# A change to a kernel

A Trainium2 kernel in raw Bass. Each change is traced through the code before it is run; then its result is given, and at the end why.

## The inputs

From the reference program:

~~~python
D_MODEL = 1024
BATCH = 1
SEQ = 256
DEPTH = 2
CTX_LEN = 256
GRID_W = 64
EPS = 1e-6
A_HEADS = 4
A_QK = 128
A_V = 256
A_WIDTH = A_HEADS * A_V
A_CHUNK = 64
F_BIAS_LO = 3.0
F_BIAS_HI = 6.0
B_HEADS = 8
B_QK = 64
B_V = 128
B_WIDTH = B_HEADS * B_V
B_QBLOCK = 128
ROPE_AXIS_DIM = B_QK // 2
ROPE_THETA = 10000.0
C_GROUPS = 4
C_GROUP_DIM = 256
C_WIDTH = C_GROUPS * C_GROUP_DIM
N_BRANCH = 3
COL_SIZES = (
    A_HEADS * A_QK, A_HEADS * A_QK, A_WIDTH, 4 * A_HEADS, A_WIDTH, A_WIDTH,
    B_HEADS * 2 * B_QK, B_HEADS * 2 * B_QK, B_WIDTH, B_WIDTH,
    C_WIDTH, C_WIDTH,
    N_BRANCH * D_MODEL,
)
D_IN = 2 * A_HEADS * A_QK + 3 * A_WIDTH + 4 * A_HEADS + 4 * B_HEADS * B_QK + 2 * B_WIDTH + 2 * C_WIDTH + N_BRANCH * D_MODEL
HEAD_DIM = 64
MEM_LEN = 256
Q_BLOCK = 128
NEG = -1e30
A_HEADS_2 = 8
A_KV_HEADS = 2
B_KV_HEADS = 2
B_WINDOW = 128
C_HEADS = 8
C_Q_RANK = 256
C_KV_RANK = 128
C_NOPE = 64
C_ROPE = 32
C_V = 64
D_HEADS = 8
D_WIN_R = 8
D_WIN_C = 16
X_HEADS = 4
def setup_inputs(seed=0):
    out = dict(first_inputs(seed))
    for name, value in second_inputs(seed + 1).items():
        if name != "x":
            out[name + "_2"] = value
    return out
def setup_inputs(seed=0):
    import zlib
    import numpy as np
    out = dict(_drawn_inputs(seed))
    spreads = {}
    factors = {'norm_w': 7.103,
     'a_norm_w': 8.0,
     'q_norm_w': 8.0,
     'k_norm_w': 8.0,
     'lambda_q1': 6.69,
     'lambda_k1': 5.162,
     'lambda_q2': 5.05,
     'lambda_k2': 6.487,
     'subln_w': 8.0,
     'g_mix_2': 3.146,
     'g_qa_2': 8.0,
     'g_ka_2': 8.0,
     'sink_b_2': 64.0,
     'g_cq_2': 8.0,
     'g_ckv_2': 8.0,
     'rpb_d_2': 4.803,
     'g_xq_2': 7.324,
     'g_mem_2': 4.435,
     'g_ffn_2': 3.16}
    for name, (base, spread) in spreads.items():
        noise = np.random.default_rng([zlib.crc32(name.encode()), seed]).standard_normal(out[name].shape)
        drawn = base * np.exp(spread * noise) if base else spread * noise
        out[name] = jnp.asarray(drawn.astype(out[name].dtype))
    for name, factor in factors.items():
        out[name] = (out[name] * factor).astype(out[name].dtype)
    return out
~~~

## The kernel

This version passes the check below. Parts that the changes do not touch are left out, as marked.

~~~python
import math
from contextlib import ExitStack
import numpy as np
import concourse.bass as bass
from concourse import mybir
F32 = mybir.dt.float32
F32R = mybir.dt.float32r
I32 = mybir.dt.int32
ALU = mybir.AluOpType
ACT = mybir.ActivationFunctionType
AX = mybir.AxisListType.X
EPS = 1e-6
# ... lines 13 to 140 left out
class Signal:
    def __init__(self, name, sem):
        self.name, self.sem, self.n, self.at = name, sem, 0, {}
    def mark(self, *events, by=1):
        self.n += by
        for event in events:
            self.at[event] = self.n
        return self.sem, by
# ... lines 149 to 151 left out
class Lane:
    def __init__(self, x, real):
        self.x, self.real, self.seen = x, real, {}
    def wait_ge(self, signal, *events):
        if not self.real:
            return
        v = max(signal.at[event] for event in events)
        if self.seen.get(signal.name, 0) < v:
            self.seen[signal.name] = v
            self.x.wait_ge(signal.sem, v)
    def wait_own(self, signal):
        if self.real and signal.n and self.seen.get(signal.name, 0) < signal.n:
            self.seen[signal.name] = signal.n
            self.x.wait_ge(signal.sem, signal.n)
def program(nc, wpk, xin, memt, vec, tabs, tabs2, rpb, out):
# ... lines 167 to 178 left out
    with ctx:
        def sb(name, shape, dt=F32):
            return ctx.enter_context(nc.sbuf_tensor(name, shape, dt))
        def signal(name):
            return Signal(name, ctx.enter_context(nc.semaphore(name)))
# ... lines 184 to 186 left out
        Y = sb("Y", [128, 8, 512])
# ... lines 188 to 195 left out
        wtab = sb("wtab", [128, 512])
        colC = sb("colC", [128, 64])
        colS = sb("colS", [128, 64])
        small = sb("small", [128, 64])
        ada = sb("ada", [128, 2, 24, 2])
# ... lines 201 to 207 stand in the diff
        act_step = signal("act_step")
        lo_split = signal("lo_split")
        dve_step = signal("dve_step")
        pool_step = signal("pool_step")
        raw_in = [signal(f"raw_in{i}") for i in range(NRAW)]
        first_in = [signal(f"first_in{i}") for i in range(NFIRST)]
        consts_in, rest_in, x_in, mem_in, memory_out, neg_out, bias_out, bias_in, result_out = (
            signal(n) for n in ("consts_in", "rest_in", "x_in", "mem_in", "memory_out", "neg_out", "bias_out", "bias_in", "result_out"))
# ... lines 216 to 221 left out
        ident, o1024, o64, o128, o256, one = (tab(n) for n in (128, 1, 2, 1, 4, 4))
# ... lines 223 to 238 left out
        def bank(b):
            return PS[:, b]
# ... lines 241 to 245 left out
        Yf = Y[:].rearrange("p k t -> p (k t)")
        first_slots = [TM[:, 2048 + 2048 * i:4096 + 2048 * i] for i in range(4)] + [Yf[:, 2048 * i:2048 * i + 2048] for i in range(2)]
# ... lines 248 to 291 left out
        a_dirs = (a_f, a_b)
        a_g, a_z, a_h, a_rr = tm(6148, [2, 512]), tm(7172, [2, 512]), tm(8196, [4, 256]), tm(8196, [2, 512])
        a_gt = TMG[:, 0:512]
        dirs = (slice(0, 4), slice(32, 36))
        a_i = [a_gt[p] for p in dirs]
        a_fg = [a_z[p, 0] for p in dirs]
        a_zero = [a_z[p, 1] for p in dirs]
        a_c = [rows[p] for p in dirs]
        a_m = [a_g[p, 0] for p in dirs]
        a_r = [a_rr[p, 1] for p in dirs]
        a_bs = [a_rr[p, 0] for p in dirs]
        a_cc = colC[:, 0:32]
        a_cm = colC[:, 32:64].rearrange("p (j h) -> p j h", h=4)
        a_spans = ({0: (), 1: ((0, 128),), 2: ((0, 256),), 3: ((0, 384),)},
                   {0: ((128, 256),), 1: (), 2: ((0, 256), (384, 512)), 3: ((0, 256),)})
        a_valid = ({i: (0, 128 * i + 128) for i in range(4)}, {0: (0, 256), 1: (128, 256), 2: (0, 512), 3: (0, 512)})
        a_masks = (mb, mf)
        a_diagonals = [TM[:, o:o + 2560].rearrange("p (i c) -> p i c", c=640)[:, :, 0:128] for o in (2052, 4100)]
        a_w = (a_b[:, 0, 0:256], a_f[:, 1, 0:256], a_b[:, 2], a_f[:, 3])
# ... lines 311 to 316 stand in the diff
            o = (0, 256, 512, 1024)[i]
            return Yf[:, o:o + a_keys(i)]
        def a_out_bank(l, i):
            if l:
                return bank(i)[:, 0:256]
# ... lines 322 to 324 left out
        def a_col(d, i, h):
            return a_cc[:, 16 * d + 4 * i + h:16 * d + 4 * i + h + 1]
# ... lines 327 to 392 left out
        rs2x2 = rs2.unsqueeze(1).to_broadcast([128, 2, 256])
# ... lines 394 to 446 left out
        def tensor_program(P):
            free = {}
            def mm(o, l, r, start=True, stop=True):
                return P.x.matmul(o, l, r, start=start, stop=stop)
            def turned(o, i):
                p = i.shape[0]
                return P.x.transpose(o, i, ident[0:p, 0:p])
            def keep(n, b):
                for _ in range(n):
                    mm(bank(b)[:, 0:128], ident, ident)
            def mm3(o, lh, ll, rh, rl, start, stop):
                mm(o, lh, rh, start, False)
                mm(o, lh, rl, False, False)
                return mm(o, ll, rh, False, stop)
# ... lines 461 to 473 left out
            def proj_halves(o, u, c0, hl, ready, k0, kn, *events, start=True, stop=True):
                w, v = weights(u)
                for k in range(kn):
                    split_done(u, k)
                    P.wait_ge(*ready(k0 + k))
                    mm(o, w[:, k, c0:c0 + 128], hl[2][:, :, k0 + k], start and k == 0, False)
                    t = mm(o[:, 0:256], v[:, k, c0:c0 + 128], hl[0][:, k0 + k], False, stop and k == kn - 1)
# ... lines 481 to 490 left out
            def sums(b, sqs, n, ocol, g, at_, *events):
                for i in range(n // 128):
                    for k, sq in enumerate(sqs):
                        t = mm(bank(b)[:, at_ + g * i:at_ + g * i + g], sq[:, 128 * i:128 * i + 128], ocol,
                               k == 0, k == len(sqs) - 1)
                t.then_inc(*pe_step.mark(*events))
            def spread(b, y, n, g, at_, *events):
                m = 128 // g
                for i in range(n // 128):
                    c = y[:, at_ + g * i:at_ + g * i + g]
                    for q in range(g):
                        t = mm(bank(b)[m * q:m * q + m, 128 * i:128 * i + 128], c[:, q:q + 1].to_broadcast([128, m]), ident)
                t.then_inc(*pe_step.mark(*events))
            def ada_unit(q):
# ... lines 505 to 518 left out
                for k in range(8):
                    j = 32 * (k % 4)
                    t = mm(bank(ada_bank(q))[j:j + 32, 0:256], scv[:, k], w[:, k, 0:256], k < 4, k >= 4)
# ... lines 522 to 532 left out
            def lam(l):
# ... lines 534 to 536 left out
                mm(bank(6)[:, 0:2], one[0:64, 0:1].to_broadcast([64, 128]), small[0:64, 0:2]).then_inc(*pe_step.mark(("lam", l)))
            def rstd_sums(l):
# ... lines 539 to 542 left out
                else:
                    for k in (0, 7):
                        if k:
                            P.wait_ge(act_step, ("square", 1, 7))
                        for i in range(4):
                            t = mm(bank(2 + i)[:, 0:1], squares[1][k][:, 128 * i:128 * i + 128], o1024[:, 0:1], k == 0, k == 7)
# ... lines 549 to 574 left out
            def branch_a(l):
# ... lines 576 to 620 left out
                def columns():
                    P.wait_ge(dve_step, ("a_rc", l))
                    for d in range(2):
                        for j in range(4):
                            for q, src in enumerate((a_r[d], a_m[d])):
                                t = P.x.transpose(bank(7 - d)[:, 16 * q + 4 * j:16 * q + 4 * j + 4], src[:, 128 * j:128 * j + 128],
                                                  ident[dirs[d], dirs[d]])
# ... lines 628 to 646 left out
                def outs(h):
                    P.wait_ge(act_step, ("a_v", l, h, 1))
                    for i in range(i0, 4):
                        P.wait_ge(act_step, ("a_wt", l, h, i))
                        last = a_keys(i) // 128 - 1
                        for j in range(last + 1):
                            t = mm(a_out_bank(l, i), a_wt(i)[:, 128 * j:128 * j + 128], a_v[:, j], j == 0, j == last)
                        if l:
                            t.then_inc(*pe_step.mark(("a_out", l, h, i)))
# ... lines 656 to 666 stand in the diff
                    else:
                        P.wait_ge(act_step, ("a_cm", l))
                    for i in range(i0, 4):
                        n = a_keys(i)
                        mm(bank(4 + i)[:, 0:n], a_qk[:, 0, 128 * i:128 * i + 128], a_qk[:, 1, 0:n]).then_inc(
# ... lines 672 to 699 left out
            def outputs_turned(l, h):
                i0 = 2 * l
                P.wait_ge(act_step, ("a_hn", l, h))
# ... lines 703 to 708 left out
            def merge(l, br, last):
# ... lines 710 to 718 left out
                def value(u, c, j, *events):
                    if j >= 2:
                        P.wait_ge(dve_step, ("m_value", l, br, j - 2))
                    elif br == "a":
                        P.wait_ge(act_step, ("a_hn", l, 3))
# ... lines 724 to 810 left out
            def slot_b(l, n):
# ... lines 812 to 819 left out
                if pj := B_SCORES[l].get(n):
# ... lines 821 to 826 left out
                    for m in range(2):
                        t = mm(bank(2 + m)[:, 0:nk], b_qt[a][64 * m:64 * m + 64, 0, 128 * t_:128 * t_ + 128],
# ... lines 829 to 838 left out
                if pj := B_VALUES[l].get(n):
# ... lines 840 to 845 left out
                    for kb in range(nk // 128):
                        t = mm(bank(5)[:, 128 * i:128 * i + 128], b_wt[pj[1] % 2][:, 128 * kb:128 * kb + 128], b_v[pj[0] % 2][:, kb, a],
                               kb == 0, kb == nk // 128 - 1)
                    t.then_inc(*pe_step.mark(("b_pv", l, *pj)))
            def branch_b(l):
# ... lines 851 to 853 left out
                P.wait_ge(rest_in, "all")
# ... lines 855 to 858 left out
                if l == 0:
                    for t_ in range(2):
                        for c, cols in enumerate((ident, perm1)):
                            mm(bank(6)[:, 128 * c + 64 * t_:128 * c + 64 * t_ + 64], rope1[0:64, c, 128 * t_:128 * t_ + 128],
                               by_half(cols[0:64, 0:64]))
                for c in range(2):
                    t = mm(bank(6)[:, 256 + 64 * c:320 + 64 * c], vcol(("qnw", "knw")[c] + str(l))[0:64].to_broadcast([64, 128]),
                           by_half(ident[0:64, 0:64]))
# ... lines 867 to 902 left out
            def branch_c(l):
# ... lines 904 to 907 left out
                def output(g):
                    P.wait_ge(act_step, ("c_uc", l, g, 0))
                    P.wait_ge(dve_step, ("c_uc", l, g, 1))
                    for kc in range(2):
# ... lines 912 to 914 left out
                        for s in seqs:
                            for a, z, col in ((0, 129, 0), (129, 256, 256)):
                                for c in range(2):
                                    t = mm(bank(6 + kc)[:, 256 * s + a:256 * s + z], CS[:, c, col + 128 * kc:col + 128 * kc + 128],
                                           c_uc[:, c, s, a:z], c == 0, c == 1)
                        t.then_inc(*pe_step.mark(("c_f2", l, g, kc)))
                for g in range(4):
# ... lines 922 to 941 left out
                    for c in range(2):
# ... lines 943 to 946 left out
                        for s in seqs:
                            for t_ in range(2):
                                t = mm(bank(2 + c)[:, 256 * s:256 * s + 256], c_u[:, 2 * s + t_, 128 * c:128 * c + 128], CS[:, t_, 512:768],
# ... lines 950 to 952 left out
            def project_out(l):
                t0, N = lay(l)
                def merged_ready(k):
                    return dve_step, ("merged", l, k)
# ... lines 957 to 1122 left out
            def self_attention():
                hm = normed("gmix0")
                P.wait_ge(consts_in, "second")
# ... lines 1126 to 1199 left out
            def latent_attention():
# ... lines 1201 to 1211 left out
                for k in range(8):
                    for n_, (a_, b_) in enumerate(((w, GB[0]), (w, GB[1]), (v, GB[0]))):
                        t = mm(bank(0)[0:32, 0:256], a_[:, k, 128:160], b_[:, k, 0:256], k == 0 and n_ == 0, k == 7 and n_ == 2)
# ... lines 1215 to 1218 left out
                for i in range(4):
# ... lines 1220 to 1229 left out
                    if i == 1:
                        P.wait_ge(dve_step, "kr")
                        mm(bank(7)[64:96, 0:256], permc[64:96, 64:96], kr[64:96, 0]).then_inc(*pe_step.mark("kr_rot"))
# ... lines 1233 to 1264 left out
                for i in range(2):
                    wv = lambda z: z[:, 0].rearrange("p (h c) -> p h c", c=128)[:, :, 64:128]
                    P.wait_ge(act_step, ("kc", 2 + i))
                    for n_, (a_, b_) in enumerate(((CKV[0], w), (CKV[0], v), (CKV[1], w))):
                        t = mm(bank(i), a_[:, 0, 128 * i:128 * i + 128], wv(b_), n_ == 0, n_ == 2)
# ... lines 1270 to 1292 left out
            def second_block(l):
# ... lines 1294 to 1313 left out
                def need(h):
                    P.wait_ge(act_step, ("xq", l, h // 2))
                    if l:
                        P.wait_ge(mem_in, "projected")
# ... lines 1318 to 1326 left out
                for j in range(22):
# ... lines 1328 to 1332 left out
                    if j == 0:
# ... lines 1334 to 1336 left out
                        for k in range(8):
                            split_done(u, k)
                            P.wait_ge(*normed(f"gffn{l}")(k))
                            for c in range(2):
                                o = gu_banks(0)[:, c]
                                mm(o, w[:, k, 128 * c:128 * c + 128], GB[2][:, :, k], k == 0, False)
                                t = mm(o[:, 0:256], v[:, k, 128 * c:128 * c + 128], GB[0][:, k], False, k == 7)
# ... lines 1344 to 1359 left out
            P.wait_ge(consts_in, "first")
# ... lines 1361 to 1395 left out
            for k in (0, 7):
# ... lines 1397 to 1400 left out
                for i in range(2):
                    t = mm(bank(6)[:, i:i + 1], sqs[k][:, 128 * i:128 * i + 128], o1024[:, 0:1], k == 0 and i == 0, k == 7 and i == 1)
# ... lines 1403 to 1405 left out
        def scalar_program(A):
            def act(o, i, f, *events, **kw):
                return A.x.activation(o, i, f, **kw).then_inc(*act_step.mark(*events))
# ... lines 1409 to 1424 left out
            def exp_table():
                act(small[:, 56:57], one[:, 0:1], ACT.Exp)
# ... lines 1427 to 1438 left out
            def head_chunks(i):
# ... lines 1440 to 1442 left out
                for c, tg in GROUPS:
                    act(xs[:, k, tg:tg + 256], xs[:, k, tg:tg + 256], ACT.Identity, ("h", 0, k), scale=s1[:, k, c:c + 1], bias=ada[:, 0, k, c:c + 1])
# ... lines 1445 to 1448 left out
            def lam(l):
                if l:
                    A.wait_ge(dve_step, ("lam", l - 1))
                A.wait_ge(pe_step, ("lam", l))
                act(small[:, 2:4], bank(6)[:, 0:2], ACT.Exp, ("lam", l))
# ... lines 1454 to 1459 stand in the diff
                def keys(h):
                    A.wait_ge(projected, ("a_k", l, h))
                    act(a_qk[:, 1], bank(1), ACT.Copy, ("a_k", l, h), scale=128.0 ** -0.5)
                    used("a_qk", 4 * l + h)
                def v_half(h, b):
# ... lines 1465 to 1476 left out
                act(a_gt, bank(2), ACT.Identity, ("a_gt", l), bias=vcol(f"bif{l}"))
# ... lines 1478 to 1482 left out
                act(a_g[:, 0], a_g[:, 0], ACT.Exp, scale=-1.0)
                A.wait_own(act_step)
                act(a_g[:, 0], a_g[:, 0], ACT.Ln, ("a_ln", l), bias=1.0)
                if l == 0:
                    queries(0)
# ... lines 1488 to 1493 stand in the diff
                        act(a_cm[:, 4 * d:4 * d + 4, :], bank(7 - d)[:, 16:32].rearrange("p (j h) -> p j h", h=4), ACT.Exp,
                            ("a_cm", l), scale=-1.0)
                if l == 0:
                    columns()
                else:
# ... lines 1499 to 1501 left out
                    for c in range(2):
                        A.wait_ge(projected, ("a_o", l, h, c))
                        if h:
                            A.wait_ge(dve_step, ("a_y", l, h - 1, 1))
                        act(a_g[:, c, 0:N], bank(c)[:, 0:N], ACT.Tanh, ("a_o", l, h, c), scale=0.5)
# ... lines 1507 to 1512 stand in the diff
                    elif l:
                        A.wait_ge(dve_step, ("merged", l - 1, 7))
                    else:
                        A.wait_ge(neg_out, "all")
                    if l == 0:
                        A.wait_ge(pe_step, ("a_turned", l, h, 1))
                        act(Yf[:, 0:512], bank(4), ACT.Copy, ("a_wt", l, h, 0), ("a_wt", l, h, 1))
# ... lines 1520 to 1527 left out
                        act(a_h[:, i], a_out_bank(l, i), ACT.Square, ("a_sq", l, h), scale=0.5, accum_out=colS[:, 24 + i:25 + i])
                def scaled(h):
                    A.wait_ge(dve_step, ("a_root", l, h))
                    for i in range(t0 // 128, 4):
                        act(a_h[:, i], a_out_bank(l, i), ACT.Copy, ("a_hn", l, h), scale=colS[:, 28 + i:29 + i])
# ... lines 1533 to 1549 stand in the diff
                    for c in range(2):
                        A.wait_ge(projected, ("a_z", l, h, c))
                        if h:
                            A.wait_ge(dve_step, ("YB", l, "a", 2 * h - 2))
                        act(a_z[:, c, 0:N], bank(c)[:, 0:N], ACT.Tanh, ("a_zt", l, h, c), scale=0.5)
# ... lines 1555 to 1581 left out
                    if l:
                        A.wait_ge(mem_in, "all")
# ... lines 1584 to 1592 left out
            def merge(l, br, last):
# ... lines 1594 to 1605 left out
                def merged(ks):
                    for k in ks:
                        A.wait_ge(projected, ("m_gate", l, br, 7))
                        A.wait_ge(pool_step, ("m_sum", l, br, k))
                        act(H[0][:, k, t0:512], Y[:, k, t0:512], ACT.Copy, ("merged", l, k))
                for j in range(8):
# ... lines 1612 to 1621 left out
                    if j == 7 and br == "c":
                        merged(range(8))
# ... lines 1624 to 1645 left out
            def slot_b(l, n, chunk=None):
# ... lines 1647 to 1662 left out
                if pj := B_SCORES[l].get(n):
# ... lines 1664 to 1669 left out
                    for m in range(2):
                        act(b_p[:, m, 0:nk], bank(2 + m)[:, 0:nk], ACT.Exp, ("b_exp", l, *pj), bias=colS[:, 34 + m:35 + m],
# ... lines 1672 to 1811 left out
            def head_tokens():
                A.wait_ge(mem_in, "head")
# ... lines 1814 to 1829 left out
            def heads(stage, n_heads, masked, scale, sink, between):
                def first(h):
# ... lines 1832 to 1835 left out
                    for qt in range(2):
                        act(P_[:, qt], s[:, qt], ACT.Exp, (stage, "exp", h), bias=nb[:, qt:qt + 1],
                            scale=1.0 if masked(h) else scale(h, qt), accum_out=sm_[:, qt:qt + 1])
                    if sink(h) is not None and h % 2:
                        A.wait_ge(dve_step, (stage, "sink_arg", h))
                        act(sink_pair(h - 1), sink_pair(h - 1), ACT.Exp, (stage, "sink", h))
# ... lines 1842 to 1896 left out
            def self_attention():
# ... lines 1898 to 1914 left out
                def between(s):
# ... lines 1916 to 1919 left out
                    if s == 1:
                        A.wait_ge(consts_in, "second")
# ... lines 1922 to 1935 left out
            def latent_attention():
# ... lines 1937 to 1943 left out
                for i in range(4):
# ... lines 1945 to 1950 left out
                    if i == 3:
# ... lines 1952 to 1955 left out
                        act(KC[64:96], kr[64:96].to_broadcast([32, 8, 256]), ACT.Copy, "kc")
# ... lines 1957 to 2034 left out
            A.wait_ge(consts_in, "first")
# ... lines 2036 to 2040 left out
            for k in range(8):
                A.wait_ge(x_in, "all")
# ... lines 2043 to 2045 left out
            for l in range(2):
# ... lines 2047 to 2068 left out
                else:
                    for k in range(8):
                        A.wait_ge(dve_step, ("x", 1, k))
                        for c, tg in GROUPS:
                            act(H[0][:, k, tg:tg + 256], xs[:, k, tg:tg + 256], ACT.Identity, ("H", 1, k), bias=ada[:, 1, k, c:c + 1])
# ... lines 2074 to 2083 left out
        def vector_program(D):
# ... lines 2085 to 2090 left out
            def stt(o, a, s, b, op0, op1, *events):
                return D.x.scalar_tensor_tensor(out=o, in0=a, scalar=s, in1=b, op0=op0, op1=op1).then_inc(*dve_step.mark(*events))
# ... lines 2093 to 2115 left out
            def root(y, t, ss, *events, more=None, eps=0.0):
# ... lines 2117 to 2129 left out
                stt(t, t, -0.5 * 0.375, v, ALU.mult, ALU.mult)
                D.wait_own(dve_step)
                stt(y, t, 1.5 * 0.375, y, ALU.add, ALU.mult)
# ... lines 2133 to 2135 left out
                stt(t, t, 64 / 9, v, ALU.mult, ALU.mult)
                D.wait_own(dve_step)
                stt(t, t, -10 / 3, t, ALU.add, ALU.mult)
                D.wait_own(dve_step)
                stt(y, t, 5.0, y, ALU.add, ALU.mult, *events)
            def accumulated(total, square, first, *events):
                if first:
                    stt(total, total, EPS * 1024 / 128, square, ALU.add, ALU.add, *events)
# ... lines 2144 to 2168 left out
            def ada_turn(q):
# ... lines 2170 to 2174 left out
                tt(ada[:, l, 2 * j:2 * j + 2, :], group_sums, vcol(f"bada{l}", 2 * j, 2).unsqueeze(2).to_broadcast([128, 2, 2]), ALU.add, ("ada", q))
# ... lines 2176 to 2180 left out
            def scales(l):
                D.wait_own(dve_step)
                for c in range(2):
                    stt(s1[:, :, c], ada[:, l, 8:16, c], 1.0, vcol(f"norm{l}", 0, 8), ALU.add, ALU.mult, ("s1", l))
            def modulated1():
                D.wait_ge(pe_step, ("rstd", 1))
                for k in range(9):
# ... lines 2188 to 2192 left out
                    if k:
                        D.wait_ge(act_step, ("H", 1, k - 1))
                        for c, tg in GROUPS:
                            stt(H[1][:, k - 1, tg:tg + 256], xs[:, k - 1, tg:tg + 256], ada[:, 1, k - 1, c:c + 1],
                                H[0][:, k - 1, tg:tg + 256], ALU.add, ALU.subtract, ("H", 1, k - 1))
            def head_scales(i):
                D.wait_own(dve_step)
                stt(s1[:, 2 * i:2 * i + 2], ada[:, 0, 8 + 2 * i:10 + 2 * i], 1.0, vcol("norm0", 2 * i, 2).unsqueeze(2).to_broadcast([128, 2, 2]),
# ... lines 2201 to 2209 left out
            def branch_a(l):
# ... lines 2211 to 2217 left out
                stt(a_g[:, 1], a_gt, 0.0, a_g[:, 0], ALU.min, ALU.subtract)
# ... lines 2219 to 2231 left out
                for d in range(2):
                    tt(a_r[d], a_bs[d], a_m[d], ALU.subtract)
                    tt(a_c[d], a_i[d], a_bs[d], ALU.subtract, ("a_rc", l))
# ... lines 2235 to 2241 left out
                for d in range(2):
                    cp(a_cc[:, 16 * d:16 * d + 16], bank(7 - d)[:, 0:16], ("a_cc", l))
                D.wait_ge(rest_in, "all")
                D.wait_own(dve_step)
                D.x.memset(a_b[:, 3, 256:384], 0.0).then_inc(*dve_step.mark())
# ... lines 2247 to 2257 stand in the diff
                    elif l:
                        used_part("a_v", 4, 1)
                    if h == 0:
                        used("a_o", 4 * l)
                    for d in range(2):
                        for i in range(i0, 4):
                            a, z = a_valid[d][i]
                            D.wait_ge(pe_step, ("a_s", l, h, i))
                            D.wait_ge(act_step, ("a_ex", l, h, d, i))
                            D.x.tensor_tensor_reduce(out=a_dirs[d][:, i, a:z], in0=bank(4 + i)[:, a:z], in1=a_dirs[d][:, i, a:z], scale=1.0,
# ... lines 2268 to 2270 left out
                    stt(den, den, -1.0, den, ALU.mult, ALU.max)
# ... lines 2272 to 2280 left out
                    for i in range(i0, 4):
                        d = i % 2
                        a, z = a_valid[d][i]
                        stt(a_w[i][:, a:z], a_dirs[d][:, i, a:z], a_den[:, d, i:i + 1], a_w[i][:, a:z], ALU.mult, ALU.add, ("a_w", l, h, i))
                    if h:
                        used("a_o", 4 * l + h)
                    for c in range(2):
                        D.wait_ge(act_step, ("a_zt", l, h, c))
                        stt(a_z[:, c, 0:N], a_z[:, c, 0:N], 1.0, bank(c)[:, 0:N], ALU.add, ALU.mult, ("a_z", l, h, c))
                    D.wait_own(dve_step)
                    stt(a_g[:, :, 0:N], a_g[:, :, 0:N], 1.0, a_z[:, :, 0:N], ALU.add, ALU.mult)
# ... lines 2292 to 2309 left out
            def outputs(l, h):
                t0, N = lay(l)
                for c in range(2):
                    D.wait_ge(pe_step, ("a_yt", l, h, c))
                    stt(a_z[:, c, 0:N], bank(4 + c)[:, 0:N], vcol(f"anw{l}", 2 * h + c), a_g[:, c, 0:N], ALU.mult, ALU.mult, ("a_y", l, h, c))
# ... lines 2315 to 2318 left out
            def merge(l, br):
                t0, N = lay(l)
                def value(j):
# ... lines 2322 to 2324 left out
                    if br == "a":
                        if l == 0 and j == 0:
                            D.wait_ge(neg_out, "all")
                        stt(Y[:, j, t0:512], sg, 1.0, bank(2 + j % 2)[:, 0:N], ALU.add, ALU.mult, ("m_value", l, br, j))
                    else:
                        tt(sg, bank(2 + j % 2)[:, 0:N], sg, ALU.mult, ("m_value", l, br, j))
                def merged(ks):
                    for k in ks:
                        D.wait_ge(act_step, ("merged", l, k))
                        tt(H[1][:, k, t0:512], Y[:, k, t0:512], H[0][:, k, t0:512], ALU.subtract, ("merged", l, k))
                if br == "a":
                    outputs(l, 3)
                for j in range(8):
                    if j:
                        value(j - 1)
                    if br == "c" and j == 7:
                        merged(range(6))
# ... lines 2342 to 2354 left out
                    if br == "c" and j == 7:
                        merged((6, 7))
                    used("m_" + br, 8 * l + j)
            def merge_b(l):
# ... lines 2359 to 2364 left out
                def value(j):
# ... lines 2366 to 2368 left out
                    stt(sg, sg, 1.0, bank(value_bank(j))[:, 0:N], ALU.add, ALU.mult, ("m_value", l, "b", j))
# ... lines 2370 to 2385 left out
            def slot_b(l, n, chunk=None, unit=()):
                t0, N = lay(l)
                st = colS
                def shares(p, j):
# ... lines 2390 to 2393 left out
                    stt(st[:, 39:40], st[:, 38:39], small[:, 10 + l:11 + l], st[:, 36:37], ALU.mult, ALU.mult)
                    stt(colC[:, i:i + 1], st[:, 36:37], EPS, st[:, 36:37], ALU.mult, ALU.mult)
                    D.wait_own(dve_step)
                    stt(b_p[:, 0, 0:nk], b_p[:, 1, 0:nk], st[:, 39:40], b_p[:, 0, 0:nk], ALU.mult, ALU.add, ("b_w", l, p, j))
# ... lines 2398 to 2405 left out
                if pg := B_OUT[l].get(n):
                    heads_, events = b_out(l, *pg)
                    D.wait_ge(act_step, events[0])
                    stt(YB[1][:, heads_, t0:512], bank(6).rearrange("p (h t) -> p h t", h=1 + l), small[:, 34 + l:35 + l],
# ... lines 2410 to 2416 left out
                if pg := B_DONE[l].get(n):
# ... lines 2418 to 2422 left out
                    for i in range(4):
                        a, t_, nk = b_tile(l, 4 * g + i)
                        stt(b_yt[k][:, i], b_yt[k][:, i], small[:, 40 + i:41 + i], b_z[p % 2][:, t_, a], ALU.mult, ALU.mult, ("b_yo", l, p, g))
            def chunk_b(l, n):
                p, kind, t_ = b_chunk(l, n)
                i, i0 = t_ // 2, l
                if t_ % 2:
                    src = bank(b_bank(l, kind, i))
                    if kind in "qk":
# ... lines 2432 to 2437 left out
                        if i:
# ... lines 2439 to 2441 left out
                            for x in range(z0 // 8, 2):
                                tt(qn[x], wide(bank(b_bank(l, kind, x))), colS[:, 8 * x:8 * x + 8].unsqueeze(2).to_broadcast([128, 8, 64]),
                                   ALU.mult, ("b_norm", l, p, kind, x))
                    elif kind == "z":
                        zt = b_z[p % 2][:, 2 * i:2 * i + 2].rearrange("p t a d -> p (t a d)")
                        D.wait_ge(act_step, ("b_zt", l, p, i))
                        stt(zt, zt, 1.0, src, ALU.add, ALU.mult, ("b_z", l, p, i))
# ... lines 2449 to 2491 left out
            def project_out(l):
# ... lines 2493 to 2495 left out
                for j in range(4):
                    for h in range(2):
                        k = 2 * j + h
                        D.wait_ge(projected, ("w_out", l, k))
                        for c, tg in GROUPS:
                            if tg >= t0:
                                stt(X[:, k, tg:tg + 256], bank(out_bank(l, j, h))[:, tg - t0:tg - t0 + 256], ada[:, l, 16 + k, c:c + 1],
# ... lines 2503 to 2531 left out
            def memory_low(k):
                D.wait_ge(act_step, ("mem_hi", k))
                stt(M2[1][:, k], MT[:, k], vcol("gmem0", k), M2[0][:, k], ALU.mult, ALU.subtract, ("mem_low", k))
            def head_tokens():
                for k in range(8):
# ... lines 2537 to 2539 left out
                    stt(MEM_HL[1][:, k], MEM[:, k], vcol("gmem1", k), MEM_HL[0][:, k], ALU.mult, ALU.subtract, ("head_low", k))
# ... lines 2541 to 2550 left out
            def head_keys(j):
                D.wait_ge(projected, ("mem_k", j))
                D.wait_ge(act_step, "mem_rs")
                tt(MEM[:, 2 * j:2 * j + 2], v2(j), mem_rs.unsqueeze(1).to_broadcast([128, 2, 256]), ALU.mult, ("mem_k", j))
            def low(name, k):
                if NORMED[name] is not None:
                    D.wait_ge(act_step, (name, "hi", k))
                    D.wait_own(dve_step)
                    stt(NORMED[name][1][:, k], X2[:, k], vcol(name, k), NORMED[name][0][:, k], ALU.mult, ALU.subtract, (name, k))
# ... lines 2560 to 2567 left out
            def heads(stage, n_heads, scale, mask, sink, between=None):
                def first(h):
# ... lines 2570 to 2574 left out
                    if mask(h) is not None:
                        if h >= 4:
                            D.wait_ge(pe_step, (stage, "wt", h - 4))
                        stt(P_, Sv, scale(h), mask(h), ALU.mult, ALU.add, (stage, "masked", h))
# ... lines 2579 to 2694 left out
            def self_attention():
                D.wait_ge(consts_in, "second")
# ... lines 2697 to 2747 left out
            def latent_attention():
# ... lines 2749 to 2799 left out
                D.wait_ge(bias_in, "all")
# ... lines 2801 to 2870 left out
            D.wait_ge(consts_in, "first")
# ... lines 2872 to 2913 left out
            for k in range(0, 8, 2):
                tt(n_x[:, k:k + 2], X2[:, k:k + 2], bank(6)[:, 0:256].unsqueeze(1).to_broadcast([128, 2, 256]), ALU.mult, ("out", k + 1))
        def pool_program(G):
# ... lines 2917 to 2935 left out
            def branch_b(l):
                G.wait_ge(rest_in, "all")
# ... lines 2938 to 2949 left out
                for n in range(1, B_BASE[l] + 1):
                    p, kind, t_ = b_chunk(l, n - 1)
                    if kind in "qk" and t_ == 3:
                        c = "qk".index(kind)
                        ones = lambda x, m: x.unsqueeze(1).to_broadcast([128, m, 64])
# ... lines 2955 to 2960 left out
                        for t in range(2):
                            x = b_qn[c][:, 2 + t].rearrange("p (g s d) -> p g s d", g=4, s=2)
                            m2 = b_m2[:, t].rearrange("p (g s d) -> p g s d", g=4, s=2)
                            sines = b_tab[:, c, 1, t].rearrange("p (s d) -> p s d", s=2).unsqueeze(1).to_broadcast([128, 4, 2, 32])
# ... lines 2965 to 2994 left out
            def second_block(l):
                if l == 0:
                    G.wait_ge(consts_in, "second")
# ... lines 2998 to 3030 left out
        def sync_program(S):
            def load(u):
                if u in early:
# ... lines 3034 to 3037 left out
                    S.x.dma_start(first_slots[f], wpk[u]).then_inc(*first_in[f].mark(u, by=16))
# ... lines 3039 to 3045 left out
                S.x.dma_start(raw[:, ring_slot(u), 0:words[u]], wpk[u, :, 0:words[u]]).then_inc(*raw_in[ring_slot(u)].mark(u, by=16))
            def bias(i):
                if i < 8:
                    S.x.dma_start(bass.AP(tensor=scratch.tensor, offset=scratch.offset + 8 * 4096 + 64 * i,
                                          ap=[[4097, 49], [512, 8], [1, 16]]),
                                  bass.AP(tensor=rpb.tensor, offset=rpb.offset + (i + 3) * 31 + 7,
                                          ap=[[0, 49], [465, 8], [1, 16]])).then_inc(*bias_out.mark("all", by=16))
                else:
                    c = i - 8 if i < 16 else i + 41
                    c0 = 0 if c < 8 else 48
                    S.x.dma_start(scratch[c, :, :, c0:c0 + 16], rpb[:, 3:11, c0 - c + 15:c0 - c + 31]).then_inc(
                        *bias_out.mark("all", by=16))
            heads_of_a, pairs_of_b = ([u for u, unit in enumerate(units) if unit[0][:2] == x] for x in ("a_", "b_"))
            bias_after = (heads_of_a[4:16] + pairs_of_b[:12])[:23]
            S.x.dma_start(V[:], vec).then_inc(*consts_in.mark(by=16))
            S.x.dma_start(ident, tabs[:, 0:128]).then_inc(*consts_in.mark("first", by=16))
            S.x.dma_start(MEM, memt.rearrange("(k p) t -> p k t", p=128)).then_inc(*mem_in.mark("head", by=16))
            for u in range(len(units)):
                load(u)
                if u == place["mem_k", 1]:
                    S.x.dma_start(X[:], xin.rearrange("(k p) t -> p k t", p=128)).then_inc(*x_in.mark("all", by=16))
                if u == place["a_v", 0]:
# ... lines 3068 to 3070 left out
                    S.x.dma_start(memory_d, MEM).then_inc(*memory_out.mark("all", by=16))
                    S.wait_ge(memory_out, "all")
                    S.x.dma_start(T[:, 140:140 + NT1 - 768], tabs[:, 768:NT1]).then_inc(*rest_in.mark("all", by=16))
                if u == place["a_o", 0]:
                    S.wait_ge(pool_step, "neg")
                    S.x.dma_start(scratch.rearrange("c h r k -> c (h r k)"), Y[0:64].rearrange("p a b -> p (a b)")).then_inc(
                        *neg_out.mark("all", by=16))
                if u in bias_after:
                    S.wait_ge(neg_out, "all")
                    bias(bias_after.index(u))
                if u == place["a_qk", 5]:
                    S.wait_ge(dve_step, ("H", 1, 7))
                    S.x.dma_start(MT, memt.rearrange("(k p) t -> p k t", p=128)).then_inc(*mem_in.mark("all", by=16))
                if u == place["ab_q", 0]:
                    S.wait_ge(dve_step, ("mem_low", 7))
                    S.x.dma_start(X[:, :, 0:256], memory_d).then_inc(*mem_in.mark("projected", by=16))
                if u == place["w_out", 4] + 2:
                    S.wait_ge(projected, ("w_out", 1, 0))
                    S.x.dma_start(T[:, 140:140 + NT2], tabs2).then_inc(*consts_in.mark("second", by=16))
                if u == place["ab_out", 1]:
                    S.wait_ge(dve_step, ("merged", 1, 7))
                    S.wait_ge(act_step, ("merged", 1, 7))
                    S.wait_ge(bias_out, "all")
                    for qt in range(2):
                        for i in range(2):
                            rr = 2 * qt + i
                            S.x.dma_start(BB[64 * i:64 * i + 64, qt], scratch[:, :, 4 - rr:8 - rr, :]).then_inc(*bias_in.mark("all", by=16))
            for k in range(0, 8, 2):
                S.wait_ge(dve_step, ("out", k + 1))
                S.x.dma_start(out.rearrange("(k p) t -> p k t", p=128)[:, k:k + 2], n_x[:, k:k + 2]).then_inc(*result_out.mark("all", by=16))
# ... lines 3101 to 3107 stand in the diff
            for f in programs:
                f(Lane(Rehearsal(), False))
        for s in signals:
            s.n = 0
        block = ctx.enter_context(nc.Block())
# ... lines 3113 to 3163 left out
        P = np.zeros((128, 128))
# ... lines 3165 to 3188 left out
def kernel(**inputs):
# ... lines 3190 to 3205 left out
    for u, (tag, kind, k0, kn, parts) in enumerate(units):
# ... lines 3207 to 3243 left out
    args = [nc.dram_tensor(f"in_{n}", a.shape, F32, kind="ExternalInput").ap() for n, a in arrays.items()]
    out = nc.dram_tensor("out_0", (1024, 256), F32, kind="ExternalOutput").ap()
# ... lines 3246 to 3248 left out
~~~

## The check

Each version is built for the chip and then run in the instruction-level simulator with its race detector on. The run must end, and the outputs must be finite and agree with the reference within bounds. A version can fail by a data race, a semaphore race, a deadlock, NaN or inf, wrong values, a read of memory that it has not written, or a refusal by the build. The simulator fills memory that was never written with NaN and refuses most reads of bytes that still belong to an earlier tile.

## Change 1, to the kernel above

~~~diff
--- before.py
+++ after.py
@@ -201,7 +201,9 @@
         s1 = sb("s1", [128, 8, 2])
         sc = sb("sc", [128, 256])
         scratch = nc.dram_tensor("bias_d", (64, 8, 8, 64), F32, kind="Internal").ap()
+        factors_d = nc.dram_tensor("factors_d", (2, 4, 512), F32, kind="Internal").ap()
         memory_d = nc.dram_tensor("memory_d", (128, 8, 256), F32, kind="Internal").ap()
+        factors_out, factors_in = signal("factors_out"), [signal(f"factors_in{i}") for i in range(2)]
         projected = signal("projected")
         pe_step = signal("pe_step")
         hi_split = signal("hi_split")
@@ -311,6 +313,9 @@
         a_den = colS[:, 8:16].rearrange("p (d i) -> p d i", d=2)
         def a_keys(i):
             return 256 if i < 2 else 512
+        def a_factor(d, h):
+            o = 1536 + 1024 * (h % 2) + 512 * d
+            return Yf[:, o:o + 512] if h else bank(2 + d)
         def a_turn_bank(i):
             return bank(4)[:, 256 * i:256 * i + 256] if i < 2 else bank(4 + i)
         def a_wt(i):
@@ -656,11 +661,10 @@
                         elif i % 2:
                             t.then_inc(*pe_step.mark(("a_out", l, h, i - 1), ("a_out", l, h, i)))
                 for h in range(4):
-                    if h:
-                        P.wait_ge(act_step, ("a_hn", l, h - 1))
-                    for d in range(2):
-                        t = mm(bank(2 + d), ident[dirs[d], 32 * d + h:32 * d + h + 1].to_broadcast([4, 128]), a_c[d])
-                    t.then_inc(*pe_step.mark(("a_pick", l, h)))
+                    for d in range(0 if h else 2):
+                        t = mm(bank(2 + d), ident[dirs[d], 32 * d:32 * d + 1].to_broadcast([4, 128]), a_c[d])
+                    if h == 0:
+                        t.then_inc(*pe_step.mark(("a_pick", l, 0)))
                     P.wait_ge(act_step, ("a_k", l, h))
                     if h:
                         P.wait_ge(dve_step, ("a_y", l, h - 1, 1))
@@ -1454,6 +1458,21 @@
             def branch_a(l):
                 t0, N = lay(l)
                 act(small[:, 57:58], one[:, 0:1], ACT.Ln)
+                def factors_stored():
+                    A.wait_ge(dve_step, ("a_rc", l))
+                    for d in range(2):
+                        A.x.dma_start(factors_d[d], a_c[d]).then_inc(*factors_out.mark(("all", l), by=16))
+                def factors_spread(h):
+                    if h == 1:
+                        A.wait_ge(factors_out, ("all", l))
+                        if l:
+                            A.wait_ge(dve_step, ("merged", l - 1, 7))
+                        else:
+                            A.wait_ge(neg_out, "all")
+                    if h == 3:
+                        A.wait_own(act_step)
+                    for d in range(2):
+                        A.x.dma_start(a_factor(d, h), factors_d[d, h:h + 1].to_broadcast([128, 512])).then_inc(*factors_in[h % 2].mark((l, h), by=16))
                 def queries(h):
                     A.wait_ge(projected, ("a_q", l, h))
                     act(a_qk[:, 0, t0:512], bank(0)[:, 0:N], ACT.Copy, ("a_q", l, h))
@@ -1488,6 +1507,7 @@
                     keys(0)
                 v_half(0, 0)
                 v_half(0, 1)
+                factors_stored()
                 def columns():
                     A.wait_ge(dve_step, ("a_cc", l))
                     for d in range(2):
@@ -1507,6 +1527,8 @@
                 if l:
                     columns()
                 o_gate(0)
+                factors_spread(1)
+                factors_spread(2)
                 def turned_weights(h):
                     if h:
                         A.wait_ge(pe_step, ("a_out", l, h - 1, 3))
@@ -1533,17 +1555,21 @@
                 for h in range(4):
                     if h == 0:
                         used("a_o", 4 * l)
-                    A.wait_ge(pe_step, ("a_pick", l, h))
-                    A.wait_ge(dve_step, ("a_cc", l))
                     if h:
+                        A.wait_ge(factors_in[h % 2], (l, h))
                         A.wait_ge(pe_step, ("a_turned", l, h - 1, 3))
+                    else:
+                        A.wait_ge(pe_step, ("a_pick", l, 0))
+                        A.wait_ge(dve_step, ("a_cc", l))
                     for d in range(2):
                         A.wait_ge(dve_step, ("a_diag", l, h, d))
                         for i in range(t0 // 128, 4):
                             for a, z in a_spans[d][i]:
-                                act(a_dirs[d][:, i, a:z], bank(2 + d)[:, a:z], ACT.Exp, ("a_ex", l, h, d, i), bias=a_col(d, i, h))
+                                act(a_dirs[d][:, i, a:z], a_factor(d, h)[:, a:z], ACT.Exp, ("a_ex", l, h, d, i), bias=a_col(d, i, h))
                         x = a_diagonals[d][:, t0 // 128:4]
                         act(x, x, ACT.Exp, *[("a_ex", l, h, d, i) for i in range(t0 // 128, 4)])
+                    if h == 1:
+                        factors_spread(3)
                     if h:
                         o_gate(h)
                         used("a_o", 4 * l + h)
@@ -2247,11 +2273,13 @@
                 for h in range(4):
                     if h:
                         D.wait_ge(pe_step, ("a_turned", l, h - 1, 3))
-                    D.wait_ge(pe_step, ("a_pick", l, h))
+                        D.wait_ge(factors_in[h % 2], (l, h))
+                    else:
+                        D.wait_ge(pe_step, ("a_pick", l, 0))
                     for d in range(2):
                         for i in range(i0, 4):
                             a0 = 128 * i
-                            stt(a_dirs[d][:, i, a0:a0 + 128], bank(2 + d)[:, a0:a0 + 128], a_col(d, i, h), a_masks[d],
+                            stt(a_dirs[d][:, i, a0:a0 + 128], a_factor(d, h)[:, a0:a0 + 128], a_col(d, i, h), a_masks[d],
                                 ALU.add, ALU.add, ("a_diag", l, h, d))
                     if l and h:
                         used("a_v", 4 + h)
@@ -3101,7 +3129,7 @@
             S.wait_ge(result_out, "all")
         programs = (tensor_program, scalar_program, vector_program, pool_program, sync_program)
         signals = [projected, pe_step, hi_split, act_step, lo_split, dve_step, pool_step, *raw_in, *first_in,
-                   consts_in, rest_in, x_in, mem_in, memory_out, neg_out, bias_out, bias_in, result_out]
+                   consts_in, rest_in, x_in, mem_in, memory_out, neg_out, bias_out, bias_in, result_out, factors_out, *factors_in]
         for _ in range(2):
             for s in signals:
                 s.n = 0
~~~

### Trace

1. The diff, hunk by hunk.
 - Hunk 1: DRAM tensor `factors_d` (2, 4, 512), and semaphores `factors_out`, `factors_in0`, `factors_in1`.
 - Hunk 2: `a_factor(d, h)`: PSUM banks 2 and 3 for h = 0, else 512 columns of `Yf`.
 - Hunk 3 (PE): picks only for h = 0; the wait on `("a_hn", l, h - 1)` is removed.
 - Hunk 4 (ACT): `factors_stored` and `factors_spread`, DMAs on the ACT queue.
 - Hunks 5 and 6: their calls, before `columns` and after `o_gate(0)`.
 - Hunk 7 (ACT): h > 0 waits on `factors_in[h % 2]`; Exp reads `a_factor`; spread 3 comes after the Exps of h = 1.
 - Hunk 8 (DVE): the same for the diagonal `stt`.
 - Hunk 9: the new signals join the reset list.

2. Columns of `Yf`. The offset is 1536 + 1024·(h % 2) + 512·d. For h = 1 the ranges are 2560–3071 and 3072–3583; for h = 2 they are 1536–2047 and 2048–2559; h = 3 repeats h = 1. `Yf` has 8·512 = 4096 columns, so nothing leaves it. `a_wt` starts at (0, 256, 512, 1024) with at most 512 keys, ending at 1536. The factors and the turned weights are disjoint.

3. Values. The old pick used column `32 * d + h` of the identity over `dirs[d]`, that is row h of `a_c[d]` on all 128 partitions. The new source `factors_d[d, h:h + 1].to_broadcast([128, 512])` is the same row. For h = 0, `32 * d` equals the old index, and `t` is set because range is 2.

4. Is `factors_d` written before it is read? `factors_stored` waits for `("a_rc", l)`, marked by the `a_c` writes; the last mark (d = 1) counts, so both rows blocks are ready. Two DMAs add 16 each: `("all", 0)` is 32, `("all", 1)` is 64. `factors_spread(1)` waits for that full value, and spreads 2 and 3 follow on the same issuing engine. The Trainium skill's DMA page says only the completion semaphore orders a dependent DMA; here the wait is explicit. The rewrite of `factors_d` in l = 1 follows ACT's waits on (0, 1), (0, 2) and (0, 3), so the l = 0 reads have landed.

5. Semaphore values. `factors_in[1]`: (0,1) = 32, (0,3) = 64, (1,1) = 96, (1,3) = 128. `factors_in[0]`: (0,2) = 32, (1,2) = 64. Two DMAs in flight share one semaphore, but each wait asks for their sum, and h = 1 and h = 2, in flight together, have different semaphores. Can an h = 3 increment meet a wait for h = 1? `factors_spread(3)` is issued after ACT itself waited for (l, 1) and for `("a_diag", l, 1, d)`, which DVE marks after its own wait. No mixed fill exists.

6. Overwrite by spread 3 of the h = 1 region. DVE's reads of it end with `a_diag` for d = 0, 1, and ACT has waited on both. ACT's own Exps still read it: issue order on ACT does not cover a DMA write, but `A.wait_own(act_step)` waits until every marked activation has completed. All of these Exps mark `act_step` through `act`. Closed.

7. First write to `Yf` in l = 0. `first_slots` 4 and 5 are the halves of `Yf`, and `Y[0:64]`, all 4096 columns, is the source of the DMA that marks `neg_out`. Spread 1 waits for `("neg_out", "all")`. That DMA follows pool event "neg", whose fill covers both halves. The fill's own waits are left out; DVE's `value(0)` also writes `Y` after this wait. In l = 1 the wait is `("merged", 0, 7)`; DVE's tt reads `Y[:, 7]`, itself after ACT's merged read. Spread 2 follows on ACT.

8. Does the early `neg_out` wait hang? `o_gate(0)` needs unit `a_o 0`, whose load the sync queue issues immediately before waiting for "neg". The pool's placement of "neg" is left out. The printed lines show nothing of head 0's Exp feeding the pool, so no cycle appears.

9. What did the removed `a_hn` wait protect? `outs(h)` overwrites the output banks (bank(i) in l = 1), which ACT's `scaled(h - 1)` reads. PE still waits for `("a_y", l, h - 1, 1)` before the scores of h. DVE makes `a_y` after `a_yt`, made by `outputs_turned(l, h - 1)`, which starts with `P.wait_ge(act_step, ("a_hn", l, h))` for that head. So PE has passed `a_hn(h - 1)` before `outs(h)`. The output-bank hazard stays ordered.

10. What else hung on `a_pick` for h > 0? ACT and DVE both keep `("a_turned", l, h - 1, 3)`, so `a_dirs` is free to be rewritten; that transpose follows the last `a_w`. ACT's next write of `a_h` comes after `o_gate(h)`, which waits for `("a_y", l, h - 1, 1)`, so PE has finished reading `a_h`. `a_cc` was awaited in h = 0. The pick's PSUM writes disappear, so no bank traffic is added.

11. Later overwrites. Merge writes `Y[:, 3]` to `Y[:, 6]` on DVE, over the factors. DVE has by then waited for every `a_ex` of h = 3, so ACT's reads ended; its own diagonal reads precede those, and ACT waited on `a_diag` for them. A question remains over `a_c`: the store reads `rows` until ACT sees `factors_out`, before the Exps of h = 0; DVE waits on `a_ex` after that. Lines 2235 to 2241 are not printed, but PE's h = 0 pick reads the same rows in that interval.

12. Another tenant of `Yf` 1536–3583 during branch a? MT's place is left out. Its DMA in l = 1 waits only for `("H", 1, 7)`, the last read of `xs`, which suggests a home outside `Y`. No printed line puts another user there.

13. Legality. `stt` now has two SBUF inputs, factor and mask; the factor starts at partition 0 and the mask matches 128 partitions. The ACT queue may issue plain fp32 DMAs. No SBUF allocation is added. Three semaphores are added. The rehearsal resets them, since hunk 9 lists them.

14. Weighing. The riskiest access is spread 3 over the h = 1 factors, closed by `A.wait_own(act_step)` together with the `a_diag` waits. Remaining doubt lies in unprinted users of `Y` and the pool's order before "neg". The forecast is a pass.

Verdict before the run: it passes the check (chance of passing: 82 in 100).

### Result

The version passed the check. It also gave the right result on a Trainium2 chip.

## Why change 1 passed

A near version failed with a semaphore race:

~~~text
SemaphoreRace: Activation (I-16458) waits for semaphore $101 factors_in >= 32, which can be met by Activation (I-16398) (incremented it to 16), Activation (I-16399) (incremented it to 32) and also by Activation (I-16400) (incremented it to 48), Activation (I-16401) (incremented it to 64): on hardware the wait may pass after either.
~~~

From that version to this one:

~~~diff
--- before.py
+++ after.py
@@ -204,5 +204,5 @@
         factors_d = nc.dram_tensor("factors_d", (2, 4, 512), F32, kind="Internal").ap()
         memory_d = nc.dram_tensor("memory_d", (128, 8, 256), F32, kind="Internal").ap()
-        factors_out, factors_in = signal("factors_out"), signal("factors_in")
+        factors_out, factors_in = signal("factors_out"), [signal(f"factors_in{i}") for i in range(2)]
         projected = signal("projected")
         pe_step = signal("pe_step")
@@ -1473,5 +1473,5 @@
                         A.wait_own(act_step)
                     for d in range(2):
-                        A.x.dma_start(a_factor(d, h), factors_d[d, h:h + 1].to_broadcast([128, 512])).then_inc(*factors_in.mark((l, h), by=16))
+                        A.x.dma_start(a_factor(d, h), factors_d[d, h:h + 1].to_broadcast([128, 512])).then_inc(*factors_in[h % 2].mark((l, h), by=16))
                 def queries(h):
                     A.wait_ge(projected, ("a_q", l, h))
@@ -1557,5 +1557,5 @@
                         used("a_o", 4 * l)
                     if h:
-                        A.wait_ge(factors_in, (l, h))
+                        A.wait_ge(factors_in[h % 2], (l, h))
                         A.wait_ge(pe_step, ("a_turned", l, h - 1, 3))
                     else:
@@ -2274,5 +2274,5 @@
                     if h:
                         D.wait_ge(pe_step, ("a_turned", l, h - 1, 3))
-                        D.wait_ge(factors_in, (l, h))
+                        D.wait_ge(factors_in[h % 2], (l, h))
                     else:
                         D.wait_ge(pe_step, ("a_pick", l, 0))
@@ -3130,5 +3130,5 @@
         programs = (tensor_program, scalar_program, vector_program, pool_program, sync_program)
         signals = [projected, pe_step, hi_split, act_step, lo_split, dve_step, pool_step, *raw_in, *first_in,
-                   consts_in, rest_in, x_in, mem_in, memory_out, neg_out, bias_out, bias_in, result_out, factors_out, factors_in]
+                   consts_in, rest_in, x_in, mem_in, memory_out, neg_out, bias_out, bias_in, result_out, factors_out, *factors_in]
         for _ in range(2):
             for s in signals:
~~~

The most fragile part is the count on `factors_in`. `factors_spread(1)` and `factors_spread(2)` are issued back to back, each with two DMAs of 16, and nothing waits between them.

The near version used one semaphore. Its message says the wait for 32 (I-16458) can be met by I-16398 and I-16399 but also by I-16400 and I-16401. Their counts, 16 to 64, are the first four increments of that semaphore, so these are the pairs for h = 1 and h = 2 in l = 0; the message itself does not name the heads. The wait could then pass before the h = 1 rows land.

The rule is in the message, and the Trainium skill's DMA page agrees: one semaphore per in-flight slot.

`factors_in[h % 2]` puts the two pairs on different semaphores. Heads 1 and 3 still share one, but `factors_spread(3)` is issued after ACT waited for `(l, 1)` and for both `("a_diag", l, 1, d)`, which DVE marks after its own wait on `(l, 1)`. Both waiters have therefore passed before the count can go beyond the awaited value; the waits of head 3 and head 2 protect l = 1 in the same way.

Spread 3 overwrites head 1's columns of `Yf`. There `A.wait_own(act_step)` holds back the DMA until ACT's Exps finish, and `a_diag` covers DVE's reads.

The trace in hindsight. The forecast was right. Step 5 decided it: h = 1 and h = 2 have different semaphores, and spread 3 comes after both waiters passed. Its totals recount correctly: 32, 64, 96, 128 on `factors_in[1]`, and 32, 64 on `factors_in[0]`. Step 6 closes the buffer reuse.

Steps 7, 8 and 12 rested on left-out lines: the pool's fill before "neg", its place, and other users of `Yf`. Steps 9 and 10 assumed unprinted parts of `outputs_turned` and of the turning transposes. The pass settles these doubts for the simulator, and the chip run gave the right result.

To carry over. When DMAs for successive heads are prefetched and each pair is waited for by its own count, not by the sum of all that are in flight, check that pairs in flight together use different semaphores, and that the next pair on the same semaphore is issued only after every waiter has passed or after the pair that the wait counts has landed.
